# A change to a kernel

A Trainium2 kernel in Tile. Each change is traced through the code before it is run; then its result is given, and at the end why.

## The inputs

From the reference program:

~~~python
D_MODEL = 1024
BATCH = 1
SEQ = 256
DEPTH = 2
GRID_W = 64
CTX_LEN = 256
N_MIXERS = 3
N_MOD = 9
NORM_EPS = 1e-6
D_FF = 2816
FFT_GROUPS = 8
FFT_GROUP_W = D_MODEL // FFT_GROUPS
RET_HEADS = D_MODEL // 256
RET_DK = D_MODEL // RET_HEADS
RET_DV = 2 * RET_DK
RET_HK = RET_HEADS * RET_DK
RET_HV = RET_HEADS * RET_DV
RET_CHUNK = 128
ROPE_BASE = 10000.0
ROPE_FREQS = RET_DK // 4
S5_GROUP = 16
S5_GROUPS = D_MODEL // S5_GROUP
S5_STATE = 64
S5_DT_MIN = 0.001
S5_DT_MAX = 0.1
S5_C_STD = 0.5
N_FNET = (DEPTH + 2) // N_MIXERS
N_RET = (DEPTH + 1) // N_MIXERS
N_S5 = DEPTH // N_MIXERS
kernel_name = 'hybrid_fourier_retention_s5_macaron_dit'
_drawn_inputs = setup_inputs
def setup_inputs(seed: int = 0) -> dict:
    key = jax.random.key(seed)
    ks = jax.random.split(key, 23)
    f32 = jnp.float32
    d = D_MODEL
    def nrm(k, shape, scale):
        return scale * jax.random.normal(k, shape, f32)
    g, p, cg = S5_GROUPS, S5_STATE, S5_GROUP
    base_logit = jnp.log(2.0 ** (5.0 + jnp.arange(RET_HEADS, dtype=f32)) - 1.0)
    return {
        'x': nrm(ks[0], (BATCH, SEQ, d), 1.0),
        'c': nrm(ks[1], (BATCH, d), 1.0),
        'ctx': nrm(ks[2], (BATCH, CTX_LEN, d), 1.0),
        'c_ctx': nrm(ks[3], (d,), 1.0),
        'w_mod': nrm(ks[4], (DEPTH, d, N_MOD * d), 0.5 * d ** -0.5),
        'b_mod': nrm(ks[5], (DEPTH, N_MOD * d), 0.02),
        'norm_g': 1.0 + nrm(ks[6], (DEPTH, 3, d), 0.02),
        'ffn_w_in': nrm(ks[7], (DEPTH, 2, d, 2 * D_FF), d ** -0.5),
        'ffn_w_out': nrm(ks[8], (DEPTH, 2, D_FF, d), D_FF ** -0.5),
        'fnet_w_out': nrm(ks[9], (N_FNET, d, d), d ** -0.5),
        'ret_w_in': nrm(ks[10], (N_RET, d, 2 * RET_HK + 2 * RET_HV), d ** -0.5),
        'ret_w_out': nrm(ks[11], (N_RET, RET_HV, d), RET_HV ** -0.5),
        'ret_decay_logit': base_logit + nrm(ks[12], (N_RET, 2, RET_HEADS), 0.1),
        's5_lam_re': -0.5 + nrm(ks[13], (N_S5, 2, g, p), 0.01),
        's5_lam_im': jnp.pi * jnp.arange(p, dtype=f32) + nrm(ks[14], (N_S5, 2, g, p), 0.01),
        's5_log_dt': jax.random.uniform(ks[15], (N_S5, 2, g), f32,
                                        math.log(S5_DT_MIN), math.log(S5_DT_MAX)),
        's5_b_re': nrm(ks[16], (N_S5, 2, g, p, cg), (2 * cg) ** -0.5),
        's5_b_im': nrm(ks[17], (N_S5, 2, g, p, cg), (2 * cg) ** -0.5),
        's5_c_re': nrm(ks[18], (N_S5, 2, g, cg, p), S5_C_STD),
        's5_c_im': nrm(ks[19], (N_S5, 2, g, cg, p), S5_C_STD),
        's5_d': nrm(ks[20], (N_S5, d), 1.0),
        's5_w_glu': nrm(ks[21], (N_S5, d, 2 * d), d ** -0.5),
        'final_norm_g': 1.0 + nrm(ks[22], (d,), 0.02),
    }
def setup_inputs(seed=0):
    import zlib
    import numpy as np
    out = dict(_drawn_inputs(seed))
    spreads = {}
    factors = {'norm_g': 5.198, 'final_norm_g': 2.828}
    for name, (base, spread) in spreads.items():
        noise = np.random.default_rng([zlib.crc32(name.encode()), seed]).standard_normal(out[name].shape)
        drawn = base * np.exp(spread * noise) if base else spread * noise
        out[name] = jnp.asarray(drawn.astype(out[name].dtype))
    for name, factor in factors.items():
        out[name] = (out[name] * factor).astype(out[name].dtype)
    return out
~~~

## The kernel

This version passes the check below. Lines that stand in the diff are not repeated here, as marked.

~~~python
import math
from contextlib import ExitStack
import numpy as np
import concourse.bass as bass
import concourse.tile as tile
from concourse import mybir
from concourse.masks import make_identity
from concourse._compat import with_exitstack
F32 = mybir.dt.float32
F32R = mybir.dt.float32r
I32 = mybir.dt.int32
AF = mybir.ActivationFunctionType
ALU = mybir.AluOpType
P = 128
D = 1024
KT = D // P
NL = 256
NT = 512
FT = 22
CHUNKS = ((0, 8), (8, 16), (16, 22))
HEADS = 4
EPS = 1e-6
HALVES = ((0, 256), (256, 512))
S_C, S_B, S_G, S_FG, S_LG, S_W = 0, 16, 160, 208, 216, 224
@with_exitstack
def hybrid_kernel(ctx: ExitStack, tc: tile.TileContext, small, xT, wm0, wm, w_in, w_out,
                  wf, wqk, wvg, wro, dft, rope, out):
    nc = tc.nc
    V, A, T = nc.vector, nc.scalar, nc.tensor
    def pool(name, bufs, **kw):
        return ctx.enter_context(tc.tile_pool(name=name, bufs=bufs, **kw))
    cst = pool("cst", 1)
    rawp = pool("rawp", 4)
    hip = pool("hip", 3)
    lop = pool("lop", 3)
    gp = pool("gp", 24)
    wk = pool("wk", 2)
    psm = pool("psm", 6, space=bass.MemoryType.PSUM)
    pss = pool("pss", 2, space=bass.MemoryType.PSUM)
    uid = [0]
    def nm(s):
        uid[0] += 1
        return f"{s}_{uid[0]}"
    def gtile(dt):
        return gp.tile([P, NT], dt, tag="g", name=nm("g"))
    def acc():
        return psm.tile([P, NT], F32, tag="mm", name=nm("mm"))
    def stat():
        return pss.tile([P, NT], F32, tag="st", name=nm("st"))
    sm = cst.tile([P, S_W], F32, name="sm")
    nc.sync.dma_start(sm, small)
    ident = cst.tile([P, P], F32, name="ident")
    make_identity(nc, ident)
    ones = cst.tile([P, 32], F32, name="ones")
# ... lines 55 to 60 stand in the diff
        nc.sync.dma_start(t, xT[:, k, :])
        h.append(t)
    cs = cst.tile([P, 2, KT], F32, name="cs")
    A.activation(cs, sm[:, S_C:S_C + 16].rearrange("p (v k) -> p v k", v=2), AF.Silu)
    c32 = cst.tile([P, KT, 32], F32, name="c32")
    V.memset(c32, 0.0)
    V.tensor_copy(c32[:, :, 0:2], cs.rearrange("p v k -> p k v"))
    def load(src, n):
        t = rawp.tile([P, 2048], F32, tag="raw", name=nm("raw"))
        nc.sync.dma_start(t[:, :n], src)
        return t
    def unit(src, n=2048):
        raw = load(src, n)
        hi = hip.tile([P, 2048], F32R, tag="hi", name=nm("hi"))
        lo = lop.tile([P, 2048], F32R, tag="lo", name=nm("lo"))
        for a in range(0, n, 1024):
            b = min(n, a + 1024)
            A.activation(hi[:, a:b], raw[:, a:b], AF.Copy)
            V.tensor_tensor(lo[:, a:b], raw[:, a:b], hi[:, a:b].bitcast(F32), op=ALU.subtract)
        return hi, lo
    def split(hi, lo, src):
        A.activation(hi, src, AF.Copy)
        V.tensor_tensor(lo, src, hi.bitcast(F32), op=ALU.subtract)
    def mm3(ps, l, r, first, last):
        T.matmul(ps, l[0], r[0], start=first, stop=False)
        T.matmul(ps, l[0], r[1], start=False, stop=False)
        T.matmul(ps, l[1], r[0], start=False, stop=last)
    mods = {}
    bias = sm[:, S_B:S_B + 144].rearrange("p (l c k) -> p l c k", l=2, c=9)
    def columns(rows):
        ps = stat()
        for q in range(4):
            T.transpose(ps[:, q * P:(q + 1) * P], rows[:, q * P:(q + 1) * P], ident)
        return ps
# ... lines 95 to 115 stand in the diff
        def piece(kp):
            raw = load(wm[n, kp], 2048)
            if kp == 0:
                for v in range(vs):
                    accs[v] = wk.tile([P, 1024], F32, tag=f"acc{v}", name=nm("acc"), bufs=1)
            for i in range(2):
                for v in range(vs):
                    w = raw[:, i * 1024:(i + 1) * 1024]
                    k = cs[:, v, 2 * kp + i:2 * kp + i + 1]
                    if kp == 0 and i == 0:
# ... lines 126 to 156 stand in the diff
        for v in range(vs):
            V.scalar_tensor_tensor(g[:, v, :], mods[l, c][:, v, :], 1.0, gn, op0=ALU.add, op1=ALU.mult)
        return g
    def half_gate(l, c, vs):
        g = cst.tile([P, 2, KT], F32, name=f"gate{l}_{c}")
# ... lines 162 to 181 stand in the diff
        sq = wk.tile([P, NT], F32, tag="sil", name=nm("sq"), bufs=3)
        w = n1 - n0
        A.activation(sq[:, :w], h[k][:, n0:n1], AF.Square)
        for v, (a, b) in enumerate(HALVES):
            if a < n0 or b > n1:
                continue
            if k == 0:
                sq_sum[v] = wk.tile([P, NL], F32, tag=f"ss{v}", name=nm("ss"), bufs=1)
                V.tensor_copy(sq_sum[v], sq[:, a - n0:b - n0])
            else:
                V.tensor_tensor(sq_sum[v], sq_sum[v], sq[:, a - n0:b - n0], op=ALU.add)
    def rstd(v):
        ps = stat()
        for t in range(2):
            T.matmul(ps[:, t:t + 1], sq_sum[v][:, t * P:(t + 1) * P], mean_col, start=True, stop=True)
        ms = wk.tile([P, 2], F32, tag="ms", name=nm("ms"))
        V.tensor_scalar(ms, ps[:, 0:2], EPS, None, op0=ALU.add)
        y = wk.tile([P, 2], F32, tag="rs", name=nm("rs"))
        rsqrt(y, ms, 2)
        pr = stat()
        for t in range(2):
            T.matmul(pr[:, t * P:(t + 1) * P], y[:, t:t + 1].to_broadcast([P, P]), ident,
                     start=True, stop=True)
        return pr
# ... lines 206 to 215 stand in the diff
            s = shift[:, v, k:k + 1]
            A.activation(u[k][0][:, a:b], t, AF.Identity, bias=s)
            V.scalar_tensor_tensor(u[k][1][:, a:b], t, s, u[k][0][:, a:b].bitcast(F32),
# ... lines 219 to 274 stand in the diff
        def go(v):
            if not st:
# ... lines 277 to 330 stand in the diff
    ffn(1, 0, u4, 2, (0, 1), go5)
    lx = sm[:, S_LG:S_LG + 8]
    lg = cst.tile([P, 8], F32, name="lg")
    dec = cst.tile([P, 8, 8], F32, name="dec")
    nx, ex, den, z, z2, pz = (dec[:, i, :] for i in range(6))
    V.tensor_scalar(nx, lx, -1.0, None, op0=ALU.mult)
    V.tensor_tensor(nx, nx, lx, op=ALU.min)
    A.activation(ex, nx, AF.Exp)
    V.tensor_scalar(den, ex, 2.0, None, op0=ALU.add)
    V.reciprocal(den, den)
    V.tensor_tensor(z, ex, den, op=ALU.mult)
    V.tensor_tensor(z2, z, z, op=ALU.mult)
    V.tensor_scalar(pz, z2, 1.0 / 17, 1.0 / 15, op0=ALU.mult, op1=ALU.add)
    for c in (13, 11, 9, 7, 5, 3, 1):
        V.tensor_tensor(pz, pz, z2, op=ALU.mult)
        V.tensor_scalar(pz, pz, 1.0 / c, None, op0=ALU.add)
    V.tensor_tensor(pz, pz, z, op=ALU.mult)
    V.tensor_scalar(nx, lx, 0.0, None, op0=ALU.min)
    V.scalar_tensor_tensor(lg, pz, -2.0, nx, op0=ALU.mult, op1=ALU.add)
    nlg = dec[:, 6, :]
    V.tensor_scalar(nlg, lg, -1.0, None, op0=ALU.mult)
    blg = dec[:, 7, :]
    V.tensor_scalar(blg, lg, 256.0, None, op0=ALU.mult)
    diff = gtile(F32)
    nc.gpsimd.iota(diff.rearrange("p (i n) -> p i n", i=2), pattern=[[-P, 2], [1, NL]], base=0,
                   channel_multiplier=-1, allow_small_or_imprecise_dtypes=True)
    cos_t, sin_t = gtile(F32), gtile(F32)
    nc.sync.dma_start(cos_t, rope[:, 0:512])
    nc.sync.dma_start(sin_t, rope[:, 512:1024])
    u6, go6 = norm_into(1, 2, 6, 7, 1)
    def masks(hd):
        f, bk = lg[:, hd:hd + 1], lg[:, 4 + hd:5 + hd]
        nb = nlg[:, 4 + hd:5 + hd]
        lat, con = gtile(F32), gtile(F32)
        t = wk.tile([P, NT], F32, tag="sil", name=nm("mt"), bufs=3)
        V.tensor_scalar(t, diff, 0.0, f, op0=ALU.max, op1=ALU.mult)
        V.tensor_scalar(lat, diff, 0.0, nb, op0=ALU.min, op1=ALU.mult)
        V.tensor_tensor(lat, lat, t, op=ALU.add)
        A.activation(lat, lat, AF.Exp)
        t2 = wk.tile([P, NT], F32, tag="sil", name=nm("mt"), bufs=3)
        A.activation(con, diff, AF.Exp, scale=f, bias=blg[:, hd:hd + 1])
        A.activation(t2, diff, AF.Exp, scale=nb, bias=blg[:, 4 + hd:5 + hd])
        V.tensor_tensor(con, con, t2, op=ALU.add)
        return lat, con
    def rotated(hi, lo, ps, j):
        c = cos_t[:, j * NL:(j + 1) * NL]
        s = sin_t[:, j * NL:(j + 1) * NL]
        m = wk.tile([P, NL], F32, tag="ut", name=nm("rm"), bufs=4)
        V.tensor_tensor(m[0:64], ps[64:128, :NL], s[64:128], op=ALU.mult)
        V.tensor_tensor(m[64:128], ps[0:64, :NL], s[0:64], op=ALU.mult)
        r = wk.tile([P, NL], F32, tag="ut", name=nm("rr"), bufs=4)
# ... lines 382 to 388 stand in the diff
        qt = (gtile(F32R), gtile(F32R))
        for j in range(2):
            ps = acc()
            for k in range(KT):
# ... lines 393 to 398 stand in the diff
            w = [x.rearrange("p (k c) -> p k c", k=4) for x in unit(wvg[1, hd, kh])]
            background()
            for n in range(2):
                for kk in range(4):
                    k = 4 * kh + kk
                    mm3(pg[n], cols(u5[k], n * P, (n + 1) * P), (w[0][:, kk, :], w[1][:, kk, :]),
# ... lines 405 to 420 stand in the diff
            w = [x.rearrange("p (k c) -> p k c", k=4) for x in unit(wvg[0, hd, kh])]
            background()
            for m in range(4):
                for kk in range(4):
                    k = 4 * kh + kk
                    mm3(pv[m], cols(u5[k], m * P, (m + 1) * P), (w[0][:, kk, :], w[1][:, kk, :]),
                        k == 0, k == KT - 1)
# ... lines 428 to 446 stand in the diff
                o = (m % 2) * NL + n * P
                mm3(ps, cols(pt[m // 2], o, o + P), vt[m], m == 0, m == 3)
            bs = wk.tile([P, 6], F32, tag="bs", name=nm("bs"))
            V.bn_stats(bs, ps)
            mv = wk.tile([P, 2], F32, tag="mv", name=nm("mv"))
            V.bn_aggr(mv, bs)
            ve = wk.tile([P, 1], F32, tag="ve", name=nm("ve"))
            V.tensor_scalar(ve, mv[:, 1:2], EPS, None, op0=ALU.add)
            y = wk.tile([P, 1], F32, tag="gy", name=nm("gy"))
            rsqrt(y, ve, 1)
# ... lines 457 to 482 stand in the diff
        for k in range(KT):
            t = wk.tile([P, NL], F32, tag="ut", name=nm("o"), bufs=4)
            V.scalar_tensor_tensor(t, h[k][:, :NL], sm[:, S_FG + k:S_FG + k + 1], pr[:, :NL],
                                   op0=ALU.mult, op1=ALU.mult)
            nc.sync.dma_start(out[:, k, :], t)
    ffn(1, 1, u6, 8, (0,), finish)
def _tables():
    n = np.arange(256)
    c = np.arange(128)
    ac = 2 * np.pi * ((c[:, None] * c[None, :]) % 128) / 128
    an = 2 * np.pi * ((n[:, None] * n[None, :]) % 256) / 256
    s = 1.0 / math.sqrt(256 * 128)
    by_tile = lambda t: t.reshape(2, 128, 256).transpose(1, 0, 2).reshape(128, 512)
    dft = np.concatenate([np.cos(ac), np.sin(ac), by_tile(s * np.cos(an)), by_tile(-s * np.sin(an))], axis=1)
    inv = np.exp(-math.log(10000.0) * np.arange(64, dtype=np.float32) / np.float32(64)).astype(np.float32)
    t = np.arange(256)
    ang = [((t // 64).astype(np.float32)[None, :] * inv[:, None]), ((t % 64).astype(np.float32)[None, :] * inv[:, None])]
    cos = np.concatenate([np.concatenate([np.cos(a), np.cos(a)], 0) for a in ang], axis=1)
    sin = np.concatenate([np.concatenate([np.sin(a), -np.sin(a)], 0) for a in ang], axis=1)
    rope = np.concatenate([cos, sin], axis=1)
    return dft.astype(np.float32), rope.astype(np.float32)
def _arrays(i):
    f = {k: np.asarray(v) for k, v in i.items()}
    small = np.concatenate([
        f["c"][0].reshape(8, 128).T, f["c_ctx"].reshape(8, 128).T,
        f["b_mod"].reshape(144, 128).T, f["norm_g"].reshape(48, 128).T,
        f["final_norm_g"].reshape(8, 128).T,
        np.broadcast_to(f["ret_decay_logit"].reshape(1, 8), (128, 8)),
# ... lines 511 to 517 stand in the diff
    wf = f["fnet_w_out"][0].reshape(8, 128, 4, 256).transpose(2, 1, 0, 3).reshape(4, 128, 2048)
    ri = f["ret_w_in"][0]
    wqk = ri[:, :2048].reshape(8, 128, 2, 4, 256).transpose(2, 3, 1, 0, 4).reshape(2, 4, 128, 2048)
    wvg = ri[:, 2048:].reshape(2, 4, 128, 2, 4, 512).transpose(3, 4, 0, 2, 1, 5).reshape(2, 4, 2, 128, 2048)
    wro = f["ret_w_out"][0].reshape(4, 4, 128, 2, 512).transpose(0, 3, 2, 1, 4).reshape(4, 2, 128, 2048)
    dft, rope = _tables()
    return [("small", small), ("xT", x), ("wm0", wm0), ("wm", wm), ("w_in", w_in), ("w_out", w_out),
            ("wf", wf), ("wqk", wqk), ("wvg", wvg), ("wro", wro), ("dft", dft), ("rope", rope)]
def build(arrays):
    import concourse.bacc as bacc
    nc = bacc.Bacc("TRN2", target_bir_lowering=False, num_devices=1)
    args = [nc.dram_tensor(f"in_{n}", a.shape, F32, kind="ExternalInput").ap() for n, a in arrays]
    args.append(nc.dram_tensor("out_x", (P, KT, NL), F32, kind="ExternalOutput").ap())
    with tile.TileContext(nc) as tc:
        hybrid_kernel(tc, *args)
    return nc
def kernel(**inputs):
    from concourse.bass_utils import run_bass_kernel_spmd
    arrays = [(n, np.ascontiguousarray(a)) for n, a in _arrays(inputs)]
    nc = build(arrays)
    r = run_bass_kernel_spmd(nc, [{f"in_{n}": a for n, a in arrays}], core_ids=[0])
    y = r.results[0]["out_x"]
    return np.ascontiguousarray(y.transpose(2, 1, 0).reshape(1, 256, 1024))
~~~

## The check

Each version is built for the chip and then run in the instruction-level simulator with its race detector on. The run must end, and the outputs must be finite and agree with the reference within bounds. A version can fail by a data race, a semaphore race, a deadlock, NaN or inf, wrong values, a read of memory that it has not written, or a refusal by the build. The simulator fills memory that was never written with NaN and refuses most reads of bytes that still belong to an earlier tile. Tile gives a tile its slot at its first write; tiles of one tag take their slots in the order in which the code first writes them, while other ready work may be reordered; a deadlock over slots is found when the kernel is built.

## Change 1, to the kernel above

~~~diff
--- before.py
+++ after.py
@@ -55,6 +55,10 @@
     V.memset(ones, 1.0)
     mean_col = cst.tile([P, 1], F32, name="mean_col")
     V.memset(mean_col, 1.0 / D)
+    sel = cst.tile([P, 2], F32, name="sel")
+    V.tensor_tensor(sel, ident[:, 0:2], ident[:, 32:34], op=ALU.add)
+    V.tensor_tensor(sel, sel, ident[:, 64:66], op=ALU.add)
+    V.tensor_tensor(sel, sel, ident[:, 96:98], op=ALU.add)
     h = []
     for k in range(KT):
         t = cst.tile([P, NT], F32, name=f"h{k}")
@@ -95,21 +99,21 @@
     def mod_tile(l, c):
         mods[l, c] = cst.tile([P, 2, KT], F32, name=f"mod{l}_{c}")
         return mods[l, c]
-    def first_mods():
+    def mod_slice(j):
+        raw = load(wm0[j], 2048)
         ps = stat()
-        for kt in range(KT):
-            raw = load(wm0[kt], 2048)
-            for j in range(4):
-                T.matmul(ps[32 * j:32 * j + 32, :], c32[:, kt, :], raw[:, j * 512:(j + 1) * 512],
-                         start=(kt == 0), stop=(kt == KT - 1), tile_position=(0, 32 * j))
-        rows = wk.tile([P, NT], F32, tag="rows", name=nm("rows"), bufs=1)
-        V.tensor_copy(rows, ps)
-        pt = columns(rows).rearrange("p (q c b x) -> p c b q x", q=4, c=2, b=2)
+        for kk in range(2):
+            for g in range(4):
+                kt = 2 * g + kk
+                T.matmul(ps[32 * g:32 * g + 32, :256], c32[:, kt, :], raw[:, kt * 256:(kt + 1) * 256],
+                         start=(kk == 0), stop=(kk == 1), tile_position=(0, 32 * g))
+        rows = wk.tile([P, 256], F32, tag="ut", name=nm("mr"), bufs=4)
+        A.activation(rows, ps[:, :256], AF.Copy)
+        pc = stat()
         for c in range(2):
-            m = mod_tile(0, c)
-            for v in range(2):
-                V.tensor_tensor(m[:, v, :].rearrange("p (b q) -> p b q", b=2), pt[:, c, :, :, v],
-                                bias[:, 0, c, :].rearrange("p (b q) -> p b q", b=2), op=ALU.add)
+            T.matmul(pc[:, 2 * c:2 * c + 2], rows[:, c * P:(c + 1) * P], sel, start=True, stop=True)
+            V.tensor_tensor(mods[0, c][:, :, j], pc[:, 2 * c:2 * c + 2], bias[:, 0, c, j:j + 1].to_broadcast([P, 2]),
+                            op=ALU.add)
     def mod_pieces(l, c, n):
         vs = 2 if (l == 0 or c < 5) else 1
         accs = {}
@@ -126,31 +130,39 @@
                         V.tensor_scalar(accs[v], w, k, None, op0=ALU.mult)
                     else:
                         V.scalar_tensor_tensor(accs[v], w, k, accs[v], op0=ALU.mult, op1=ALU.add)
-            if kp == 3:
-                ps = stat()
-                for v in range(vs):
-                    for b in range(2):
-                        j = 2 * v + b
-                        T.matmul(ps[32 * j:32 * j + 32, :], ones, accs[v][:, b * 512:(b + 1) * 512],
-                                 start=True, stop=True, tile_position=(0, 32 * j))
-                rows = wk.tile([P, NT], F32, tag="rows", name=nm("rows"), bufs=1)
-                if vs == 1:
-                    V.memset(rows, 0.0)
-                A.activation(rows[:64 * vs], ps[:64 * vs], AF.Copy)
-                pt = columns(rows).rearrange("p (q v b x) -> p v b q x", q=4, v=2, b=2)
-                m = mod_tile(l, c)
-                for v in range(vs):
-                    V.tensor_tensor(m[:, v, :].rearrange("p (b q) -> p b q", b=2), pt[:, v, :, :, 0],
-                                    bias[:, l, c, :].rearrange("p (b q) -> p b q", b=2), op=ALU.add)
-        return [lambda kp=kp: piece(kp) for kp in range(4)]
+        def reduce():
+            ps = stat()
+            for v in range(vs):
+                for b in range(2):
+                    j = 2 * v + b
+                    T.matmul(ps[32 * j:32 * j + 32, :], ones, accs[v][:, b * 512:(b + 1) * 512],
+                             start=True, stop=True, tile_position=(0, 32 * j))
+            rows = accs["r"] = wk.tile([P, NT], F32, tag="rows", name=nm("rows"), bufs=1)
+            if vs == 1:
+                V.memset(rows, 0.0)
+            A.activation(rows[:64 * vs], ps[:64 * vs], AF.Copy)
+        def finish():
+            pt = columns(accs["r"]).rearrange("p (q v b x) -> p v b q x", q=4, v=2, b=2)
+            m = mod_tile(l, c)
+            for v in range(vs):
+                V.tensor_tensor(m[:, v, :].rearrange("p (b q) -> p b q", b=2), pt[:, v, :, :, 0],
+                                bias[:, l, c, :].rearrange("p (b q) -> p b q", b=2), op=ALU.add)
+        return [lambda kp=kp: piece(kp) for kp in range(4)] + [reduce, finish]
     pending = []
     for n, (l, c) in enumerate([(0, c) for c in range(2, 9)] + [(1, c) for c in range(9)]):
-        pending += mod_pieces(l, c, n)
+        steps = mod_pieces(l, c, n)
+        if n:
+            pending[-1].append(steps[0])
+            pending += [[x] for x in steps[1:4]]
+        else:
+            pending += [[x] for x in steps[:4]]
+        pending += [[steps[4]], [steps[5]]]
     tick = [0]
     def background():
         tick[0] += 1
-        if pending and (tick[0] <= 34 or tick[0] % 2 == 0):
-            pending.pop(0)()
+        if pending and (tick[0] <= 40 or tick[0] % 2 == 0):
+            for x in pending.pop(0):
+                x()
     def scaled_gain(l, j, c, vs):
         g = cst.tile([P, 2, KT], F32, name=f"gain{l}_{j}")
         gn = sm[:, S_G + (3 * l + j) * 8:S_G + (3 * l + j) * 8 + 8]
@@ -162,20 +174,19 @@
         V.tensor_scalar(g[:, :vs, :], mods[l, c][:, :vs, :], 0.5, None, op0=ALU.mult)
         return g
     def rsqrt(y, v, n):
-        i = wk.tile([P, 2], I32, tag="ri", name=nm("ri"))
-        V.tensor_scalar(i[:, :n], v.bitcast(I32), 1, None, op0=ALU.logical_shift_right)
-        j = wk.tile([P, 2], I32, tag="rj", name=nm("rj"))
-        V.tensor_scalar(j[:, :n], i[:, :n], -1.0, float(0x5F3759DF), op0=ALU.mult, op1=ALU.add)
+        G = nc.gpsimd
         hv = wk.tile([P, 2], F32, tag="rh", name=nm("rh"))
         V.tensor_scalar(hv[:, :n], v, -0.5, None, op0=ALU.mult)
+        j = wk.tile([P, 2], I32, tag="rj", name=nm("rj"))
+        V.tensor_scalar(j[:, :n], v.bitcast(I32), -0.5, float(0x5F3759DF), op0=ALU.mult, op1=ALU.add)
         cur = j[:, :n].bitcast(F32)
         for s in range(3):
-            a = wk.tile([P, 2], F32, tag="ra", name=nm("ra"))
-            V.tensor_tensor(a[:, :n], cur, cur, op=ALU.mult)
             b = wk.tile([P, 2], F32, tag="rb", name=nm("rb"))
-            V.tensor_tensor(b[:, :n], a[:, :n], hv[:, :n], op=ALU.mult)
+            for t in range(n):
+                G.scalar_tensor_tensor(b[:, t:t + 1], cur[:, t:t + 1], hv[:, t:t + 1], cur[:, t:t + 1],
+                                       op0=ALU.mult, op1=ALU.mult)
             nxt = y if s == 2 else wk.tile([P, 2], F32, tag="ry", name=nm("ry"))[:, :n]
-            V.scalar_tensor_tensor(nxt, b[:, :n], 1.5, cur, op0=ALU.add, op1=ALU.mult)
+            G.scalar_tensor_tensor(nxt, b[:, :n], 1.5, cur, op0=ALU.add, op1=ALU.mult)
             cur = nxt
     sq_sum = {}
     def square(k, n0, n1):
@@ -206,10 +217,11 @@
     def new_u():
         return [tuple(cst.tile([P, NT], F32R, tag=f"u{x}{k}", name=nm("u")) for x in "hl")
                 for k in range(KT)]
-    def modnorm(u, v, gain, shift):
+    def modnorm(u, v, gain, shift, pr=None, ks=range(KT)):
         a, b = HALVES[v]
-        pr = rstd(v)
-        for k in range(KT):
+        if pr is None:
+            pr = rstd(v)
+        for k in ks:
             t = wk.tile([P, NL], F32, tag="ut", name=nm("ut"), bufs=4)
             V.scalar_tensor_tensor(t, h[k][:, a:b], gain[:, v, k:k + 1], pr[:, :NL],
                                    op0=ALU.mult, op1=ALU.mult)
@@ -219,56 +231,86 @@
                                    op0=ALU.add, op1=ALU.subtract)
     def cols(pair, a, b):
         return pair[0][:, a:b], pair[1][:, a:b]
-    def ffn(l, i, u, gate_c, streams, done):
+    def swiglu(g, f, a, b, pab):
+        n = b - a
+        s = wk.tile([P, NT], F32, tag="sil", name=nm("sil"), bufs=3)
+        A.activation(s[:, :n], pab[0][:, :n], AF.Silu)
+        V.tensor_tensor(s[:, :n], s[:, :n], pab[1][:, :n], op=ALU.mult)
+        split(g[f][0][:, a:b], g[f][1][:, a:b], s[:, :n])
+    def in_unit(l, i, f):
+        return [x.rearrange("p (k s c) -> p k s c", k=KT, s=2) for x in unit(w_in[l, i, f])]
+    def lead(g, u, units, a, b, step=None):
+        pab = [[acc() for _ in range(2)] for _ in units]
+        for k in range(KT):
+            if step is not None:
+                step(k)
+            for f, w in enumerate(units):
+                for s in range(2):
+                    mm3(pab[f][s][:, :b - a], (w[0][:, k, s, :], w[1][:, k, s, :]), cols(u[k], a, b),
+                        k == 0, k == KT - 1)
+        for f in range(len(units)):
+            swiglu(g, f, a, b, pab[f])
+    def ffn(l, i, u, gate_c, streams, done, first=None):
         parts = [(HALVES[v], (v,)) for v in streams]
-        full = [((0, 256 * len(streams)), tuple(streams))]
+        full = ((0, 256 * len(streams)), tuple(streams))
         for ci, (f0, f1) in enumerate(CHUNKS):
-            g = {}
-            for f in range(f0, f1):
-                w = unit(w_in[l, i, f])
-                w = [x.rearrange("p (k s c) -> p k s c", k=KT, s=2) for x in w]
+            g = {f: (gtile(F32R), gtile(F32R)) for f in range(f0, f1)}
+            fs = f0
+            if ci == 0:
+                if first is not None:
+                    fs = first(g, u)
+                else:
+                    units = []
+                    for f in range(2):
+                        units.append(in_unit(l, i, f))
+                    for (a, b), _ in parts:
+                        lead(g, u, units, a, b)
+                    fs = 2
+            for f in range(fs, f1):
+                w = in_unit(l, i, f)
                 background()
-                gh, gl = gtile(F32R), gtile(F32R)
-                g[f] = (gh, gl)
-                for (a, b), _ in (parts if f < 2 else full):
-                    n = b - a
-                    pab = []
-                    for s in range(2):
-                        ps = acc()
-                        for k in range(KT):
-                            mm3(ps[:, :n], (w[0][:, k, s, :], w[1][:, k, s, :]), cols(u[k], a, b),
-                                k == 0, k == KT - 1)
-                        pab.append(ps)
-                    s = wk.tile([P, NT], F32, tag="sil", name=nm("sil"), bufs=3)
-                    A.activation(s[:, :n], pab[0][:, :n], AF.Silu)
-                    V.tensor_tensor(s[:, :n], s[:, :n], pab[1][:, :n], op=ALU.mult)
-                    split(gh[:, a:b], gl[:, a:b], s[:, :n])
-            if ci == 0:
-                gate = half_gate(l, gate_c, len(streams))
+                (a, b), _ = full
+                pab = []
+                for s in range(2):
+                    ps = acc()
+                    for k in range(KT):
+                        mm3(ps[:, :b], (w[0][:, k, s, :], w[1][:, k, s, :]), cols(u[k], a, b),
+                            k == 0, k == KT - 1)
+                    pab.append(ps)
+                swiglu(g, f, a, b, pab)
             nf = f1 - f0
+            last = ci == len(CHUNKS) - 1
+            def out_tiles(dp, w, part):
+                (a, b), vs = part
+                for dd in range(2):
+                    d = 2 * dp + dd
+                    ps = acc()
+                    for f in range(nf):
+                        mm3(ps[:, :b - a], (w[0][:, f, dd, :], w[1][:, f, dd, :]),
+                            cols(g[f0 + f], a, b), f == 0, f == nf - 1)
+                    for v in vs:
+                        x, y = HALVES[v]
+                        V.scalar_tensor_tensor(h[d][:, x:y], ps[:, x - a:y - a], gate[:, v, d:d + 1],
+                                               h[d][:, x:y], op0=ALU.mult, op1=ALU.add)
+                    if last:
+                        square(d, a, b)
+            held = []
             for dp in range(4):
                 w = unit(w_out[l, i, dp, :, f0 * 256:f1 * 256], nf * 256)
                 w = [x.rearrange("p (f d c) -> p f d c", d=2, c=P) for x in w]
-                background()
-                last = ci == len(CHUNKS) - 1
-                for (a, b), vs in (parts if last and dp == 3 else full):
-                    for dd in range(2):
-                        d = 2 * dp + dd
-                        ps = acc()
-                        for f in range(nf):
-                            mm3(ps[:, :b - a], (w[0][:, f, dd, :], w[1][:, f, dd, :]),
-                                cols(g[f0 + f], a, b), f == 0, f == nf - 1)
-                        for v in vs:
-                            x, y = HALVES[v]
-                            V.scalar_tensor_tensor(h[d][:, x:y], ps[:, x - a:y - a], gate[:, v, d:d + 1],
-                                                   h[d][:, x:y], op0=ALU.mult, op1=ALU.add)
-                        if last:
-                            square(d, a, b)
-                    if last and dp == 3:
-                        done(vs[0])
-    first_mods()
-    for k in range(KT):
-        square(k, 0, NT)
+                if not (last and dp >= 2):
+                    background()
+                if ci == 0 and dp == 0:
+                    gate = half_gate(l, gate_c, len(streams))
+                if last and dp >= 2:
+                    held.append((dp, w))
+                else:
+                    out_tiles(dp, w, full)
+            if last:
+                for part in parts:
+                    for dp, w in held:
+                        out_tiles(dp, w, part)
+                    done(part[1][0])
     def norm_into(l, j, c_shift, c_scale, vs):
         u = new_u()
         st = {}
@@ -277,54 +319,91 @@
                 st["g"] = scaled_gain(l, j, c_scale, vs)
             modnorm(u, v, st["g"], mods[l, c_shift])
         return u, go
-    u, go = norm_into(0, 0, 0, 1, 2)
-    go(0)
-    go(1)
+    def first(g, u):
+        for c in range(2):
+            mod_tile(0, c)
+        gain = cst.tile([P, 2, KT], F32, name="gain0_0")
+        units = []
+        for j in range(2):
+            mod_slice(j)
+            units.append(in_unit(0, 0, j))
+        for k in range(KT):
+            square(k, 0, NT)
+        pb = gtile(F32)
+        for v, (a, b) in enumerate(HALVES):
+            V.tensor_copy(pb[:, a:b], rstd(v)[:, :NL])
+        pr = [pb[:, a:b] for a, b in HALVES]
+        units.append(in_unit(0, 0, 2))
+        def step(k):
+            if k + 2 < KT:
+                mod_slice(k + 2)
+            if k in (5, 7):
+                background()
+            V.tensor_scalar(gain[:, :, k], mods[0, 1][:, :, k], 1.0, sm[:, S_G + k:S_G + k + 1],
+                            op0=ALU.add, op1=ALU.mult)
+            for v in range(2):
+                modnorm(u, v, gain, mods[0, 0], pr[v], (k,))
+        lead(g, u, units, 0, NT, step)
+        return 3
+    u = new_u()
     u2, go2 = norm_into(0, 1, 3, 4, 2)
-    ffn(0, 0, u, 2, (0, 1), go2)
+    ffn(0, 0, u, 2, (0, 1), go2, first)
     dh, dl = unit(dft, 1280)
     dchan = (dh[:, 0:256], dl[:, 0:256])
     def dtok(s, i):
         o = 256 + s * 512 + i * 256
         return dh[:, o:o + 256], dl[:, o:o + 256]
-    fr = {}
+    fr = {k: (gtile(F32R), gtile(F32R)) for k in range(KT)}
+    mid = {}
+    def channels(v, k):
+        ps = acc()
+        for i in range(2):
+            a = 256 * v + i * P
+            mm3(ps[:, i * 256:(i + 1) * 256], cols(u2[k], a, a + P), dchan, True, True)
+        mid[v, k] = (gtile(F32R), gtile(F32R))
+        split(mid[v, k][0], mid[v, k][1], ps)
+    def tokens(v, k):
+        ph, pl = mid.pop((v, k))
+        pf = acc()
+        for i in range(2):
+            for s in range(2):
+                o = i * 256 + s * P
+                mm3(pf[:, :NL], (ph[:, o:o + P], pl[:, o:o + P]), dtok(s, i),
+                    i == 0 and s == 0, i == 1 and s == 1)
+        a, b = HALVES[v]
+        split(fr[k][0][:, a:b], fr[k][1][:, a:b], pf[:, :NL])
+    seq = [(v, k) for v in range(2) for k in range(KT)]
+    for i in range(len(seq) + 2):
+        if i < len(seq):
+            channels(*seq[i])
+        if i >= 2:
+            tokens(*seq[i - 2])
+    u3, go3 = norm_into(0, 2, 6, 7, 2)
+    def mix_tiles(ep, w, part):
+        (a, b), vs = part
+        for dd in range(2):
+            d = 2 * ep + dd
+            ps = acc()
+            for k in range(KT):
+                mm3(ps[:, :b - a], (w[0][:, k, dd, :], w[1][:, k, dd, :]), cols(fr[k], a, b),
+                    k == 0, k == KT - 1)
+            for v in vs:
+                x, y = HALVES[v]
+                V.scalar_tensor_tensor(h[d][:, x:y], ps[:, x - a:y - a], mods[0, 5][:, v, d:d + 1],
+                                       h[d][:, x:y], op0=ALU.mult, op1=ALU.add)
+            square(d, a, b)
+    held = []
+    for ep in range(4):
+        w = [x.rearrange("p (k d c) -> p k d c", d=2, c=P) for x in unit(wf[ep])]
+        if ep < 2:
+            background()
+            mix_tiles(ep, w, ((0, NT), (0, 1)))
+        else:
+            held.append((ep, w))
     for v in range(2):
-        for k in range(KT):
-            if v == 0:
-                fr[k] = (gtile(F32R), gtile(F32R))
-            ps = acc()
-            for i in range(2):
-                a = 256 * v + i * P
-                mm3(ps[:, i * 256:(i + 1) * 256], cols(u2[k], a, a + P), dchan, True, True)
-            ph, pl = gtile(F32R), gtile(F32R)
-            split(ph, pl, ps)
-            pf = acc()
-            for i in range(2):
-                for s in range(2):
-                    o = i * 256 + s * P
-                    mm3(pf[:, :NL], (ph[:, o:o + P], pl[:, o:o + P]), dtok(s, i),
-                        i == 0 and s == 0, i == 1 and s == 1)
-            a, b = HALVES[v]
-            split(fr[k][0][:, a:b], fr[k][1][:, a:b], pf[:, :NL])
-    u3, go3 = norm_into(0, 2, 6, 7, 2)
-    for ep in range(4):
-        w = unit(wf[ep])
-        w = [x.rearrange("p (k d c) -> p k d c", d=2, c=P) for x in w]
-        background()
-        for (a, b), vs in ([(HALVES[0], (0,)), (HALVES[1], (1,))] if ep == 3 else [((0, NT), (0, 1))]):
-            for dd in range(2):
-                d = 2 * ep + dd
-                ps = acc()
-                for k in range(KT):
-                    mm3(ps[:, :b - a], (w[0][:, k, dd, :], w[1][:, k, dd, :]), cols(fr[k], a, b),
-                        k == 0, k == KT - 1)
-                for v in vs:
-                    x, y = HALVES[v]
-                    V.scalar_tensor_tensor(h[d][:, x:y], ps[:, x - a:y - a], mods[0, 5][:, v, d:d + 1],
-                                           h[d][:, x:y], op0=ALU.mult, op1=ALU.add)
-                square(d, a, b)
-            if ep == 3:
-                go3(vs[0])
+        for ep, w in held:
+            mix_tiles(ep, w, (HALVES[v], (v,)))
+        go3(v)
     u4, go4 = norm_into(1, 0, 0, 1, 2)
     ffn(0, 1, u3, 8, (0, 1), go4)
     u5, go5 = norm_into(1, 1, 3, 4, 2)
@@ -382,7 +461,7 @@
         V.tensor_tensor(r, ps[:, :NL], c, op=ALU.mult)
         V.tensor_tensor(r, r, m, op=ALU.add)
         split(hi, lo, r)
-    for hd in range(HEADS):
+    def project(hd):
         lat, con = masks(hd)
         w = [x.rearrange("p (k d c) -> p k d c", d=2, c=P) for x in unit(wqk[0, hd])]
         background()
@@ -393,6 +472,16 @@
                 mm3(ps[:, :NL], (w[0][:, k, j, :], w[1][:, k, j, :]), cols(u5[k], 0, NL),
                     k == 0, k == KT - 1)
             rotated(qt[0][:, j * NL:(j + 1) * NL], qt[1][:, j * NL:(j + 1) * NL], ps, j)
+        w = [x.rearrange("p (k d c) -> p k d c", d=2, c=P) for x in unit(wqk[1, hd])]
+        background()
+        kt = []
+        for j in range(2):
+            kt.append((gtile(F32R), gtile(F32R)))
+            ps = acc()
+            for k in range(KT):
+                mm3(ps, (w[0][:, k, j, :], w[1][:, k, j, :]), u5[k], k == 0, k == KT - 1)
+            rotated(kt[j][0][:, 0:NL], kt[j][1][:, 0:NL], ps, j)
+            split(kt[j][0][:, NL:], kt[j][1][:, NL:], ps[:, NL:])
         sg = [gtile(F32) for _ in range(2)]
         pg = [acc() for _ in range(2)]
         for kh in range(2):
@@ -405,16 +494,18 @@
                         k == 0, k == KT - 1)
         for n in range(2):
             A.activation(sg[n], pg[n], AF.Silu)
-        w = [x.rearrange("p (k d c) -> p k d c", d=2, c=P) for x in unit(wqk[1, hd])]
-        background()
-        kt = []
-        for j in range(2):
-            kt.append((gtile(F32R), gtile(F32R)))
+        pt = []
+        for mp in range(2):
             ps = acc()
-            for k in range(KT):
-                mm3(ps, (w[0][:, k, j, :], w[1][:, k, j, :]), u5[k], k == 0, k == KT - 1)
-            rotated(kt[j][0][:, 0:NL], kt[j][1][:, 0:NL], ps, j)
-            split(kt[j][0][:, NL:], kt[j][1][:, NL:], ps[:, NL:])
+            for mi in range(2):
+                m = 2 * mp + mi
+                for j in range(2):
+                    mm3(ps[:, mi * NL:(mi + 1) * NL], cols(kt[j], m * P, (m + 1) * P),
+                        cols(qt, j * NL, (j + 1) * NL), j == 0, j == 1)
+            s = wk.tile([P, NT], F32, tag="sil", name=nm("sc"), bufs=3)
+            V.scalar_tensor_tensor(s, ps, 1.0 / 16, lat if mp == 0 else con, op0=ALU.mult, op1=ALU.mult)
+            pt.append((gtile(F32R), gtile(F32R)))
+            split(pt[mp][0], pt[mp][1], s)
         pv = [acc() for _ in range(4)]
         vt = []
         for kh in range(2):
@@ -428,19 +519,7 @@
         for m in range(4):
             vt.append((gtile(F32R), gtile(F32R)))
             split(vt[m][0], vt[m][1], pv[m])
-        pt = []
-        for mp in range(2):
-            ps = acc()
-            for mi in range(2):
-                m = 2 * mp + mi
-                for j in range(2):
-                    mm3(ps[:, mi * NL:(mi + 1) * NL], cols(kt[j], m * P, (m + 1) * P),
-                        cols(qt, j * NL, (j + 1) * NL), j == 0, j == 1)
-            s = wk.tile([P, NT], F32, tag="sil", name=nm("sc"), bufs=3)
-            V.scalar_tensor_tensor(s, ps, 1.0 / 16, lat if mp == 0 else con, op0=ALU.mult, op1=ALU.mult)
-            pt.append((gtile(F32R), gtile(F32R)))
-            split(pt[mp][0], pt[mp][1], s)
-        zt = [(gtile(F32R), gtile(F32R)) for _ in range(2)]
+        zs = []
         for n in range(2):
             ps = acc()
             for m in range(4):
@@ -457,26 +536,44 @@
             z_ = wk.tile([P, NT], F32, tag="sil", name=nm("z"), bufs=3)
             V.scalar_tensor_tensor(z_, ps, mv[:, 0:1], sg[n], op0=ALU.subtract, op1=ALU.mult)
             A.activation(z_, z_, AF.Copy, scale=y)
+            zs.append(z_)
+        return zs
+    def turned(zs):
+        zt = [(gtile(F32R), gtile(F32R)) for _ in range(2)]
+        for n in range(2):
             px = stat()
             for q in range(4):
-                T.transpose(px[:, q * P:(q + 1) * P], z_[:, q * P:(q + 1) * P], ident)
+                T.transpose(px[:, q * P:(q + 1) * P], zs[n][:, q * P:(q + 1) * P], ident)
             for q in range(2):
                 src = px[:, q * 256:(q + 1) * 256].rearrange("p (e c) -> p e c", e=2)
                 dst = [x.rearrange("p (e c) -> p e c", e=2)[:, :, n * P:(n + 1) * P] for x in zt[q]]
                 split(dst[0], dst[1], src)
-        for eh in range(2):
-            w = [x.rearrange("p (k c) -> p k c", k=4) for x in unit(wro[hd, eh])]
-            background()
-            for ee in range(4):
-                d = 4 * eh + ee
-                ps = acc()
-                for q in range(4):
-                    mm3(ps[:, :NL], (w[0][:, q, ee * P:(ee + 1) * P], w[1][:, q, ee * P:(ee + 1) * P]),
-                        cols(zt[q // 2], (q % 2) * NL, (q % 2 + 1) * NL), q == 0, q == 3)
-                V.scalar_tensor_tensor(h[d][:, :NL], ps[:, :NL], mods[1, 5][:, 0, d:d + 1], h[d][:, :NL],
-                                       op0=ALU.mult, op1=ALU.add)
-                if hd == HEADS - 1:
-                    square(d, 0, NL)
+        return zt
+    def ret_out(hd, zt, eh):
+        w = [x.rearrange("p (k c) -> p k c", k=4) for x in unit(wro[hd, eh])]
+        background()
+        for ee in range(4):
+            d = 4 * eh + ee
+            ps = acc()
+            for q in range(4):
+                mm3(ps[:, :NL], (w[0][:, q, ee * P:(ee + 1) * P], w[1][:, q, ee * P:(ee + 1) * P]),
+                    cols(zt[q // 2], (q % 2) * NL, (q % 2 + 1) * NL), q == 0, q == 3)
+            V.scalar_tensor_tensor(h[d][:, :NL], ps[:, :NL], mods[1, 5][:, 0, d:d + 1], h[d][:, :NL],
+                                   op0=ALU.mult, op1=ALU.add)
+            if hd == HEADS - 1:
+                square(d, 0, NL)
+    zt = None
+    for hd in range(HEADS):
+        zs = project(hd)
+        if hd:
+            ret_out(hd - 1, zt, 0)
+            nxt = turned(zs)
+            ret_out(hd - 1, zt, 1)
+            zt = nxt
+        else:
+            zt = turned(zs)
+    for eh in range(2):
+        ret_out(HEADS - 1, zt, eh)
     go6(0)
     def finish(v):
         pr = rstd(0)
@@ -511,7 +608,7 @@
     ], axis=1)
     x = np.concatenate([f["x"][0].T, f["ctx"][0].T], axis=1).reshape(8, 128, 512).transpose(1, 0, 2)
     wmod = f["w_mod"]
-    wm0 = wmod[0].reshape(8, 128, 9, 1024)[:, :, 0:2].reshape(8, 128, 2048)
+    wm0 = wmod[0].reshape(8, 128, 9, 8, 128)[:, :, 0:2].transpose(3, 1, 0, 2, 4).reshape(8, 128, 2048)
     wm = wmod.reshape(2, 4, 2, 128, 9, 1024).transpose(0, 4, 1, 3, 2, 5).reshape(18, 4, 128, 2048)[2:]
     w_in = f["ffn_w_in"].reshape(2, 2, 8, 128, 2, 22, 128).transpose(0, 1, 5, 3, 2, 4, 6).reshape(2, 2, 22, 128, 2048)
     w_out = f["ffn_w_out"].reshape(2, 2, 22, 128, 4, 256).transpose(0, 1, 4, 3, 2, 5).reshape(2, 2, 4, 128, 5632)
~~~

### Trace

1. The hunks, in order.
 - New constant `sel` [P,2], built from four slices of `ident`.
 - `first_mods` becomes `mod_slice(j)`: stat banks, tag "ut", new `wm0` layout.
 - `mod_pieces` splits its tail into `reduce` and `finish`; `pending` becomes a list of lists; the tick limit goes from 34 to 40.
 - `rsqrt` drops the shift and moves its Newton steps to `nc.gpsimd`; tags "ri" and "ra" go.
 - `modnorm` takes `pr` and `ks`.
 - `ffn` gains `lead`, `first`, `held`, and g tiles named up front.
 - `first(g, u)` fuses the opening norm into `lead`.
 - The Fourier part becomes a pipeline of `channels` and `tokens`; the last two `wf` units are held.
 - Retention becomes `project`, `turned` and `ret_out`, reordered.
 - The host relayouts `wm0`.

2. `sel`: column v sums `ident[:, v]`, `ident[:, 32+v]`, `ident[:, 64+v]` and `ident[:, 96+v]`. It is 1 where p = 32g+v. `make_identity` writes `ident` earlier, and all operands start at partition 0.

3. `wm0`: the new axes are (kt, p, c, j, x), and `transpose(3, 1, 0, 2, 4)` gives (j, p, kt, c, x). `raw[:, kt * 256:(kt + 1) * 256]` is therefore (c, x) for one kt. With `kt = 2 * g + kk`, quadrant g sums kt 2g and 2g+1: 0,1 for g=0 and 6,7 for g=3, so all eight kt are covered. Row 32g+v holds stream v, and the other rows are zeros from `c32`, so all 128 rows of `ps[:, :256]` are written.
 Does a `start` destroy another group? The four groups share one bank in different quadrants, and the Trainium skill on PSUM says `first_mm` clears bank × quadrants written, so they are independent. kk=1 accumulates in its own quadrant.

4. `T.matmul(pc[:, 2 * c:2 * c + 2], rows[:, c * P:(c + 1) * P], sel, ...)` gives out[x, v] = sum of rows[32g+v, c*128+x] over g, which is the full modulation. It goes to `mods[0, c][:, :, j]`, [P,2], with the bias for channel tile j broadcast over v. c=1's start clears only bits; the finished c=0 data stays. The VectorE read of `pc` against the next matmul in that bank is ordered by Tile's same-bank tracking. The add has one PSUM input. This closes.

5. Are slices ready for `step(k)`? Slices 0 and 1 run before `lead`; step 0 runs slice 2, step 5 runs slice 7, and steps 6 and 7 run none. Slice k always precedes the gain for k. `mod_tile(0, c)` runs first, so the names exist. `pr[v]` is SBUF `pb`, filled from `rstd(v)` after all eight `square` calls. The h DMAs come earlier in the code.

6. Does `lead` exhaust PSUM? Three units times two halves is six `acc` tiles, exactly `psm`'s 6. Inside the loop, `mod_slice` and `background` use only `stat`. Each stat tile is drained without needing an acc. hi/lo: three units hold all three slots, while the inner loads take only `raw`. The next `in_unit` comes after `lead` in code, and its slot waits only on lead's matmuls. No cycle.
 The ordinary path holds two units and four acc tiles. The second part's four need two slots that the first part's `swiglu` releases.

7. Are modulations finished before use? `pending` has 6 items for n=0 and 5 for each later n; the finish of n is in item 6+5n, 81 in all. Simulated ticks:
 - ffn(0,0): 2 in `lead`, 5 for f=3..7, then dp 0 makes 8. `half_gate(0,2)` needs 6. The end of the ffn is 8+3+12+6+2 = 31; `go2` needs item 16.
 - `wf`: tick 32, and (0,5) needs 21; `go3` after tick 33 needs 31.
 - ffn(0,1): 6+1 gives tick 40, and the gate (0,8) needs 36. Its end is tick 63 with 40+11 = 51 pops; `go4` needs 46.
 - ffn(1,0): at tick 70, 55 pops, and the gate needs 51. At tick 93, 66 pops; `go5` needs 61.
 - Retention: `ret_out` needs item 66, met on entry. 24+8 calls reach tick 125 with all 81 popped; `go6` needs 76 and the last gate 81.
 Every read of `mods[l, c]` finds its name.

8. `[steps[5], next steps[0]]` share an item. Next p0 rewrites the one-slot `acc{v}` after `reduce` has read it; "rows" is read by `finish` before the next `reduce`. For vs == 1, `memset` fills the other rows. This closes.

9. `rsqrt`: `v.bitcast(I32)` times -0.5 plus the magic constant gives the same seed to within rounding of fp32 integers, and three Newton steps absorb it. b = cur·(-0.5v)·cur, then (b+1.5)·cur: correct. All operands are SBUF, as the Trainium skill on PSUM requires of GpSimd. Does a Pool instruction read another core's rows? No: it is elementwise on the same partitions, and Tile inserts the waits anyway. For n=2 the scalar pointer is per column through the t loop; for n=1, `y` is [P,1]. The skill does not name `scalar_tensor_tensor` among GpSimd operations, so a refusal there is a residual risk and not shown.

10. g slots, 24. Chunk 0: 16 tiles plus `pb` is 17; `pb` is named later but written first, and slots go at first write.
 Fourier: `fr` is 16, with `mid` for i-2, i-1 and i making 6, total 22. The previous chunk's 12 tiles are read out earlier in code.
 Retention at `pt`: diff, cos, sin 3, old zt 4, lat/con 2, qt 2, kt 4, sg 2, pt 4 = 21. Then lat, con, qt and kt are dead: 3+4+2+4+8 for `vt` = 21. `nxt` needs 4 beside old zt after pt and vt die. This fits.

11. "sil", 3 slots: `zs` keeps two z tiles across `ret_out(hd - 1, zt, 0)`. That call squares only if its head is 3, which happens after the loop, when z is already turned. The next `project`'s sil tiles come after `turned`. No stall cycle. `pv` holds four acc tiles after `pg` is drained into `sg`.

12. Shared u slots: `u2` is named before `u` is written, but its first write is in `go2`, after all first-ffn input matmuls. `u3` is written in `go3(0)`, after every `channels` read of `u2`. `go6` follows all `project` reads of `u5`.

13. Held output units: dp 2 and 3 keep two of three hi/lo slots and no further unit is loaded before they are used. For part 0, `out_tiles` runs d=4..7 on columns 0:256, then `done(0)`; d=0..3 were squared over both halves already. `sq_sum[v]` therefore has all eight terms before `rstd(v)`. The same holds for `mix_tiles`, and for ffn(1,1) with its one part. `gate` is set at ci 0, dp 0, before any `out_tiles`.

14. Space: cst ≈ 53.9 KB with `sel`, raw/hi/lo/g 131,072 B, wk ≈ 23.2 KB, total ≈ 208.2 KB (kB of 1000) against about 212,800 B usable. "ri" and "ra" leave, so the small tiles do not grow on net.

15. No fault follows from the lines. The riskiest access is reading `mods[0, 0][:, v, k]` while later slices are still being written; `if k + 2 < KT: mod_slice(k + 2)` with slices 0 and 1 ahead closes it. What remains is the builder's acceptance of the GpSimd form. The forecast is a pass.

Verdict before the run: it passes the check (chance of passing: 83 in 100).

### Result

The version was refused by the build.

~~~text
ValueError: I-264: Engine Pool is invalid for TensorScalarPtr instruction. Must be DVE. A scalar_tensor_tensor runs only on the Vector engine (DVE), and the compiler refuses the program. Use nc.vector.scalar_tensor_tensor
  line 261, in ffn: fs = first(g, u)
  line 334, in first: V.tensor_copy(pb[:, a:b], rstd(v)[:, :NL])
  line 211, in rstd: rsqrt(y, ms, 2)
  line 186, in rsqrt: G.scalar_tensor_tensor(b[:, t:t + 1], cur[:, t:t + 1], hv[:, t:t + 1], cur[:, t:t + 1],
~~~

## Trying a fix

The ValueError is the residual risk that steps 9 and 15 of the trace named: GpSimd's acceptance of `scalar_tensor_tensor`. Line 186 is the per-column call in `rsqrt`, reached first from `rstd(v)` through lines 334 and 211. The later `G.scalar_tensor_tensor` with 1.5 has the same fault, so both need a form that Pool accepts.

~~~diff
--- before.py
+++ after.py
@@ -56,4 +56,6 @@
     mean_col = cst.tile([P, 1], F32, name="mean_col")
     V.memset(mean_col, 1.0 / D)
+    c15 = cst.tile([P, 2], F32, name="c15")
+    V.memset(c15, 1.5)
     sel = cst.tile([P, 2], F32, name="sel")
     V.tensor_tensor(sel, ident[:, 0:2], ident[:, 32:34], op=ALU.add)
@@ -183,9 +185,9 @@
         for s in range(3):
             b = wk.tile([P, 2], F32, tag="rb", name=nm("rb"))
-            for t in range(n):
-                G.scalar_tensor_tensor(b[:, t:t + 1], cur[:, t:t + 1], hv[:, t:t + 1], cur[:, t:t + 1],
-                                       op0=ALU.mult, op1=ALU.mult)
+            G.tensor_tensor(b[:, :n], cur, cur, op=ALU.mult)
+            G.tensor_tensor(b[:, :n], b[:, :n], hv[:, :n], op=ALU.mult)
+            G.tensor_tensor(b[:, :n], b[:, :n], c15[:, :n], op=ALU.add)
             nxt = y if s == 2 else wk.tile([P, 2], F32, tag="ry", name=nm("ry"))[:, :n]
-            G.scalar_tensor_tensor(nxt, b[:, :n], 1.5, cur, op0=ALU.add, op1=ALU.mult)
+            G.tensor_tensor(nxt, b[:, :n], cur, op=ALU.mult)
             cur = nxt
     sq_sum = {}
~~~

Each Newton step becomes four `tensor_tensor` calls on GpSimd, an operation the Trainium skill describes there, and still computes cur·(1.5 − 0.5·v·cur²). All operands are float32 in SBUF, on the same partitions. The constant `c15` adds one small tile to the roughly 5 KB the trace leaves spare. No slot order changes. The main risk is a later fault that the refusal at the first `rsqrt` hid, in slots, space or the reordered retention. Chance of passing: 85 in 100.

The patched version passed the check.

The run confirms that the rewritten `rsqrt` builds and gives values within bounds in the simulator; the patched version was not run on a chip. The patch cures the fault for the check and keeps the Newton steps on GpSimd. It gives up the two-operation fused form and the per-column `t` loop, and adds the constant tile `c15`. The message names only the first call site in `rsqrt`; the second falls under the same rule, and the patch mends both.

## Why change 1 failed

The rule that decides the case comes from the message: this fused instruction belongs to the Vector engine alone, wherever its operands lie. Values, slots and order play no part. Before the change the closing form was `V.scalar_tensor_tensor(nxt, b[:, :n], 1.5, cur, ...)`, and the other product was two `V.tensor_tensor` calls, so the refused pairing of engine and instruction never arose.

On a chip. The build refuses this version, so no program exists and nothing reaches a chip.

The trace in hindsight. Step 9 went wrong in its weighing. It saw the deciding point, called it "a residual risk and not shown", and let it pass because operand memory and partitions were fine. Whether Pool accepts the instruction was left unsettled. The printed code gave a warning: in the kernel before the change every printed `scalar_tensor_tensor` is on `V`, and only the changed lines put it on `G`. The Trainium skill's Vector engine page also names `scalar_tensor_tensor` in its account of that engine's instructions, while its GPSIMD page works through `tensor_tensor`.

Step 15 was wrong to conclude that "No fault follows from the lines" and to forecast a pass, and it should have ranked this above the `mods` read. The patched version keeps the rest of the reordering, with the three "sil" slots of step 11, and it built and ran without a deadlock.

To carry over. When a change moves an instruction from `nc.vector` to `nc.gpsimd`, check that Pool accepts that very instruction, apart from whether its operands are in SBUF. For `scalar_tensor_tensor` the build refuses Pool, while the same arithmetic as separate `tensor_tensor` calls built there.
